# A change to a kernel

A Trainium2 kernel in Tile. Each change is traced through the code before it is run; then its result is given, and at the end why.

## The inputs

From the reference program:

~~~python
D_MODEL = 1024
BATCH = 1
SEQ = 1024
DEPTH = 2
N_MIXERS = 4
GRID_W = 64
EPS = 1e-6
D_FF = 4 * D_MODEL
ROPE_THETA = 10000.0
NA_HEADS = 16
NA_HEAD_DIM = D_MODEL // NA_HEADS
NA_WIN_ROWS = 8
NA_WIN_COLS = 16
NA_Q_ROWS = 2
NA_COL_BLOCK = NA_WIN_COLS
NA_COL_BAND = 2 * NA_WIN_COLS
GDN_HEADS = 8
GDN_DK = D_MODEL // GDN_HEADS
GDN_DV = D_MODEL // GDN_HEADS
GDN_CONV = 5
GDN_CHUNK = 64
MLA_HEADS = 16
MLA_Q_RANK = 3 * D_MODEL // 4
MLA_KV_RANK = D_MODEL // 4
MLA_NOPE = 64
MLA_ROPE = 32
MLA_V = 64
MLA_Q_BLOCK = 128
RET_HEADS = 8
RET_DK = D_MODEL // RET_HEADS
RET_DV = 2 * D_MODEL // RET_HEADS
RET_CHUNK = 128
kernel_name = 'hybrid_bidir_na_gdn_mla_retention'
~~~

The reference program's inputs, by name, type and shape:

~~~text
x: float32 [1, 1024, 1024]
na_norm: float32 [1, 1024]
na_w_qkv: float32 [1, 1024, 3072]
na_rpb: float32 [1, 16, 15, 31]
na_w_o: float32 [1, 1024, 1024]
gdn_norm: float32 [1, 1024]
gdn_w_in: float32 [1, 1024, 4128]
gdn_conv: float32 [1, 3072, 5]
gdn_a_log_f: float32 [1, 8]
gdn_a_log_b: float32 [1, 8]
gdn_dt_bias_f: float32 [1, 8]
gdn_dt_bias_b: float32 [1, 8]
gdn_o_norm: float32 [1, 128]
gdn_w_o: float32 [1, 1024, 1024]
mla_norm: float32 [0, 1024]
mla_w_in: float32 [0, 1024, 1056]
mla_q_norm: float32 [0, 768]
mla_w_uq: float32 [0, 768, 1536]
mla_kv_norm: float32 [0, 256]
mla_w_ukv: float32 [0, 256, 2048]
mla_w_o: float32 [0, 1024, 1024]
ret_norm: float32 [0, 1024]
ret_w_in: float32 [0, 1024, 6144]
ret_gn: float32 [0, 2048]
ret_w_o: float32 [0, 2048, 1024]
mlp_norm: float32 [2, 1024]
mlp_w1: float32 [2, 1024, 4096]
mlp_w2: float32 [2, 4096, 1024]
final_norm: float32 [1024]
~~~

## The kernel

This version passes the check below. Parts that the changes do not touch are left out, as marked.

~~~python
# ... lines 1 to 3 stand in the diff
from concourse import mybir
from concourse._compat import with_exitstack
FP32 = mybir.dt.float32
F32R = mybir.dt.float32r
AF = mybir.ActivationFunctionType
ALU = mybir.AluOpType
PSUM = bass.MemoryType.PSUM
DRAM = bass.MemoryType.DRAM
P = 128
S = 1024
D = 1024
ND = D // P
# ... lines 16 to 22 stand in the diff
        pool = lambda name, **k: ctx.enter_context(tc.tile_pool(name=name, bufs=1, **k))
        self.const = pool("const")
        self.sb = pool("sb")
        self.ps = pool("ps", space=PSUM)
        self.dram = pool("dram", space=DRAM)
        self.wk = self.pw = None
        nc = tc.nc
        c = self.const
        self.ident = c.tile([P, P], FP32, name="ident")
        nc.sync.dma_start(out=self.ident, in_=h["ident"])
        self.ones = c.tile([P, P], FP32, name="ones")
        nc.vector.memset(self.ones, 1.0)
        self.mhalf = c.tile([P, 1], FP32, name="mhalf")
        nc.vector.memset(self.mhalf, -0.5)
        self.phalf = c.tile([P, 1], FP32, name="phalf")
        nc.vector.memset(self.phalf, 0.5)
        self.n = 0
    @contextmanager
    def phase(self, name):
        with self.tc.tile_pool(name=name, bufs=1, reuse_waits="tile") as wk, \
                self.tc.tile_pool(name=name + "_ps", bufs=1, space=PSUM, reuse_waits="tile") as pw:
            self.wk, self.pw = wk, pw
            yield
    def work(self, tag, shape=None, bufs=1, dt=FP32):
        return self.wk.tile(shape or [P, S], dt, tag=tag, name=self.uid(tag), bufs=bufs)
    def bank(self, tag, shape, bufs):
        return self.pw.tile(shape, FP32, tag=tag, name=self.uid(tag), bufs=bufs)
    def uid(self, s):
        self.n += 1
        return f"{s}_{self.n}"
    def big(self, tag, name=None, bufs=1, dt=FP32, shape=None):
        return self.sb.tile(shape or [P, S], dt, tag=tag, name=self.uid(name or tag), bufs=bufs)
    def half(self, tag, bufs=2):
        return (self.wk if tag == "acc" else self.sb).tile([P, HALF], FP32, tag=tag, name=self.uid(tag), bufs=bufs)
    def gain(self, src, tag):
        t = self.const.tile([P, ND], FP32, name=tag)
        self.nc.sync.dma_start(out=t, in_=src.rearrange("(a p) -> p a", p=P))
        return t
    def weight(self, src):
        nc = self.nc
        out = []
        for r0 in range(0, src.shape[0], HALF):
            nk = min(HALF, src.shape[0] - r0) // P
            raw = self.wraw()
            nc.sync.dma_start(out=raw[:, :nk], in_=src[r0:r0 + nk * P].rearrange("(a p) c -> p a c", p=P))
            out += self.split_w(raw, nk)
        return out
    def wraw(self):
        return self.sb.tile([P, 4, P], FP32, tag="wraw", name=self.uid("wraw"), bufs=3)
    def split_w(self, raw, nk=4):
        nc = self.nc
        hi = self.sb.tile([P, 4, P], F32R, tag="whi", name=self.uid("whi"), bufs=3)
        lo = self.sb.tile([P, 4, P], F32R, tag="wlo", name=self.uid("wlo"), bufs=3)
        nc.scalar.copy(out=hi[:, :nk], in_=raw[:, :nk])
        nc.vector.tensor_tensor(out=lo[:, :nk], in0=raw[:, :nk], in1=hi[:, :nk].bitcast(FP32), op=ALU.subtract)
        return [(hi[:, k], lo[:, k]) for k in range(nk)]
    def job(self, w, xs, evac):
        nc = self.nc
        for half in range(2):
            sl = slice(half * HALF, (half + 1) * HALF)
            ps = self.ps.tile([P, HALF], FP32, tag="mm", name=self.uid("mm"), bufs=2)
            n, last = 0, 3 * len(w) - 1
            for (whi, wlo), (xhi, xlo) in zip(w, xs):
                for a, b in ((whi, xhi), (whi, xlo), (wlo, xhi)):
                    nc.tensor.matmul(out=ps, lhsT=a, rhs=b[:, sl], start=n == 0, stop=n == last)
                    n += 1
            evac(half, sl, ps)
    def norm_tile(self, d, gain, st):
        nc = self.nc
        h = self.h[d]
        hi = self.big(f"xhi{d}", dt=F32R)
        lo = self.big(f"xlo{d}", dt=F32R)
        nc.scalar.activation(out=hi, in_=h, func=AF.Copy, scale=gain[:, d:d + 1])
        nc.vector.scalar_tensor_tensor(out=lo, in0=h, scalar=gain[:, d:d + 1], in1=hi.bitcast(FP32),
                                       op0=ALU.mult, op1=ALU.subtract)
        st["x"].append((hi, lo))
        self.sumsq(d, st)
    def sumsq(self, d, st):
        nc = self.nc
        if d == 0:
            st["acc"] = [self.half("acc") for _ in range(2)]
        for half in range(2):
            hv = self.h[d][:, half * HALF:(half + 1) * HALF]
# ... lines 106 to 108 left out
            else:
                sq = self.half("r2")
# ... lines 111 to 114 left out
        ps = self.ps.tile([P, NT], FP32, tag="mm", name=self.uid("mm"), bufs=2)
# ... lines 116 to 126 left out
        for half in range(2):
            ps = self.ps.tile([P, HALF], FP32, tag="mm", name=self.uid("mm"), bufs=2)
# ... lines 129 to 142 left out
        st = {"x": []}
# ... lines 144 to 146 left out
                ps = self.ps.tile([P, HALF], FP32, tag="mm", name=self.uid("mm"), bufs=2)
# ... lines 148 to 155 left out
    def mlp(self, st, w1, w2, after, reorder=False):
        nc = self.nc
        x, rstd = st["x"], st["rstd"]
        nblk = w1.shape[1] // D
        for b in range(nblk):
            a = []
            for f in range(ND):
                c0 = b * D + f * P
                ahi = self.work(f"ahi{f}", dt=F32R)
                alo = self.work(f"alo{f}", dt=F32R)
                def evac(half, sl, ps):
                    r = self.half("r")
                    q = self.half("r2")
                    nc.vector.scalar_tensor_tensor(out=r, in0=ps, scalar=0.0, in1=rstd[:, sl], op0=ALU.max, op1=ALU.mult)
                    nc.scalar.activation(out=ahi[:, sl], in_=r, func=AF.Square)
                    nc.gpsimd.tensor_tensor(out=q, in0=r, in1=r, op=ALU.mult)
                    nc.vector.tensor_tensor(out=alo[:, sl], in0=q, in1=ahi[:, sl].bitcast(FP32), op=ALU.subtract)
                self.job(self.weight(w1[:, c0:c0 + P]), x, evac)
                a.append((ahi, alo))
            for d in range(ND):
                moved = reorder and b == nblk - 1
                hn = self.big("rstd", name="hseq") if moved else self.h[d]
                def evac(half, sl, ps):
                    h = self.h[d]
                    if moved:
                        v = lambda a: a.rearrange("p (t r c) -> p t r c", r=16, c=8)
                        out = hn.rearrange("p (r t c) -> p t r c", r=16, c=8)[:, 4 * half:4 * half + 4]
                        for t in range(4):
                            nc.vector.tensor_tensor(out=out[:, t], in0=v(ps)[:, t], in1=v(h[:, sl])[:, t], op=ALU.add)
                    else:
                        nc.vector.tensor_tensor(out=h[:, sl], in0=ps, in1=h[:, sl], op=ALU.add)
# ... lines 187 to 190 left out
    def final_tile(self, d, gain, st):
# ... lines 192 to 196 left out
        for half in range(2):
            sl = slice(half * HALF, (half + 1) * HALF)
# ... lines 199 to 201 left out
            for j in range(4):
                nc.tensor.transpose(out=ps[:, j, :], in_=hw[:, j * P:(j + 1) * P],
                                    identity=self.ident)
# ... lines 205 to 219 left out
    def na_bias_table(self, rpb):
        nc = self.nc
        tab = self.dram.tile([16, 8, 15, 56], FP32, name="natab")
        for g in range(2):
            src = self.work("rpb", [120, 31], 2)
# ... lines 225 to 233 left out
    def na(self, st, wqkv, rpb):
        nc = self.nc
        x, rstd, rcol = st["x"], st["rstd"], st["rcol"]
        tab = self.na_bias_table(rpb)
        v = [self.work(f"v{t}") for t in range(NT)]
        for cg in range(2):
            ws = []
            for i in range(4):
                raw = self.work("wvraw", [P, 2, HALF], 2)
                c0 = 2 * D + cg * HALF
# ... lines 244 to 249 left out
            for t in range(NT):
                tk = slice(t * P, (t + 1) * P)
                ps = self.ps.tile([P, HALF], FP32, tag="mm", name=self.uid("mm"), bufs=2)
                n = 0
                for k in range(ND):
                    hi, lo = ws[k // 2]
                    xhi, xlo = x[k]
# ... lines 257 to 265 left out
        def load_bias(n):
            for hh in range(2):
                for r in range(16):
                    r0 = min(max(r - 4, 0), 8)
# ... lines 270 to 273 left out
        for n in range(8):
# ... lines 275 to 279 left out
            self.job(self.weight(wqkv[:, n * P:(n + 1) * P]), x, evac_q)
            self.job(self.weight(wqkv[:, D + n * P:D + (n + 1) * P]), x, evac_k)
            if n < 7:
                load_bias(n + 1)
            on = self.work(f"o{n}")
            o.append(on)
            for t4 in range(2):
                ops = self.bank("o", [P, HALF], 2)
                for t in range(4 * t4, 4 * t4 + 4):
# ... lines 289 to 291 left out
                    c0 = 24 if t == 0 else (40 if t == 7 else 0)
                    pts = []
                    for hh in range(2):
                        pr = slice(64 * hh, 64 * hh + 64)
                        sps = self.bank("s", [P, 3 * P], 2)
# ... lines 297 to 299 left out
                        nm, sm, rc = [self.work(tg, [P, 1], 4) for tg in ("nm", "sm", "rc")]
                        nc.vector.tensor_tensor_reduce(out=s[:, :w], in0=sps[:, :w],
                                                       in1=bias[n % 2 * 2 + hh][:, :, c0:c0 + 8 * nb],
                                                       op0=ALU.add, op1=ALU.min, scale=-1.0, scalar=3.0e38, accum_out=nm)
                        nc.scalar.activation(out=e[:, :w].rearrange("p (b r c) -> p r b c", b=nb, c=8),
                                             in_=s[:, :w].rearrange("p (r b c) -> p r b c", b=nb, c=8),
                                             func=AF.Exp, scale=-1.0, bias=nm, accum_out=sm)
                        s = e[:, :w]
                        nc.vector.reciprocal(out=rc, in_=sm)
                        nc.vector.tensor_scalar(out=s, in0=s, scalar1=rc, scalar2=None, op0=ALU.mult)
                        tps = self.bank("pt", [P, 3 * P], 2)
                        for j in range(nb):
                            nc.tensor.transpose(out=tps[:, j * P:(j + 1) * P], in_=s[:, j * P:(j + 1) * P], identity=self.ident)
                        pt = self.half("r2")[:, :w]
                        if hh == 0:
                            nc.scalar.copy(out=pt, in_=tps[:, :w])
                        else:
                            nc.vector.tensor_copy(out=pt, in_=tps[:, :w])
                        pts.append(pt)
# ... lines 319 to 324 left out
                nc.scalar.copy(out=on[:, t4 * HALF:(t4 + 1) * HALF], in_=ops)
        y = []
        for n in range(8):
            hi, lo = self.big(f"xhi{n}", dt=F32R), self.big(f"xlo{n}", dt=F32R)
            nc.scalar.copy(out=hi, in_=o[n])
            nc.vector.tensor_tensor(out=lo, in0=o[n], in1=hi.bitcast(FP32), op=ALU.subtract)
            y.append((hi, lo))
        return y
    def out_proj(self, y, wo, after):
        nc = self.nc
        for d in range(ND):
            def evac(half, sl, ps):
                h = self.h[d]
                nc.vector.tensor_tensor(out=h[:, sl], in0=ps, in1=h[:, sl], op=ALU.add)
            self.job(self.weight(wo[:, d * P:(d + 1) * P]), y, evac)
            after(d)
    def spill(self, d):
        if d == 0:
            self.hs = self.dram.tile([ND, P, S], FP32, tag="hs", name=self.uid("hs"), bufs=1)
        self.nc.sync.dma_start(out=self.hs[d], in_=self.h[d])
    def unspill(self):
        self.h = []
        for d in range(ND):
            h = self.work(f"h{d}")
            self.nc.sync.dma_start(out=h, in_=self.hs[d])
            self.h.append(h)
    def gdn_consts(self):
        nc = self.nc
        self.masks = []
        for i in range(4):
            m = self.wk.tile([P, P], F32R, tag=f"mask{i}", name=self.uid("mask"), bufs=1)
            raw = self.half("r")[:, :P]
            nc.sync.dma_start(out=raw, in_=self.in_["masks"][i])
            nc.scalar.copy(out=m, in_=raw)
            self.masks.append(m)
    def gdn_gates(self, st, w, a_log, dt):
        nc = self.nc
        wt = []
        for r0 in range(0, D, HALF):
            raw = self.wraw()
# ... lines 365 to 371 stand in the diff
        self.job(wt, st["x"], evac)
        nps = self.bank("pa", [P, 8, 2, 2, 8], 2)
        for b in range(8):
            nc.tensor.transpose(out=nps[:, b].rearrange("p a d h -> p (a d h)"), in_=bgt[0:32, b * P:(b + 1) * P],
                                identity=self.ident[0:32, 0:32])
        row = self.work("xt", [P, 2, 2, 8])
        for d in range(2):
            nc.sync.dma_start(out=row[:, 0, d, :], in_=dt[d].unsqueeze(0).broadcast_to([P, 8]))
            nc.sync.dma_start(out=row[:, 1, d, :], in_=a_log[d].unsqueeze(0).broadcast_to([P, 8]))
        nc.scalar.activation(out=row[:, 1], in_=row[:, 1], func=AF.Exp)
        sh = [P, 2, 8, 8]
        self.beta = beta = self.work("beta", sh)
        g, u, e = [self.work(t, sh) for t in ("ld", "xi", "xd")]
        x = self.work("yd", sh)
        for d in range(2):
            nc.scalar.activation(out=beta[:, d], in_=nps[:, :, 0, d], func=AF.Tanh, scale=0.5)
            nc.vector.tensor_tensor(out=x[:, d], in0=nps[:, :, 1, d], in1=row[:, 0, d].unsqueeze(1).broadcast_to([P, 8, 8]), op=ALU.add)
        nc.vector.tensor_scalar(out=beta, in0=beta, scalar1=1.0, scalar2=0.5, op0=ALU.add, op1=ALU.mult)
        nc.vector.scalar_tensor_tensor(out=e, in0=x, scalar=-1.0, in1=x, op0=ALU.mult, op1=ALU.min)
        nc.scalar.activation(out=e, in_=e, func=AF.Exp)
        nc.vector.tensor_scalar(out=u, in0=e, scalar1=1.0, scalar2=None, op0=ALU.add)
        nc.scalar.activation(out=g, in_=u, func=AF.Ln)
        nc.vector.scalar_tensor_tensor(out=u, in0=u, scalar=-1.0, in1=e, op0=ALU.add, op1=ALU.subtract)
        nc.vector.tensor_tensor(out=g, in0=g, in1=u, op=ALU.subtract)
        nc.vector.scalar_tensor_tensor(out=g, in0=x, scalar=0.0, in1=g, op0=ALU.max, op1=ALU.add)
        for d in range(2):
            nc.vector.scalar_tensor_tensor(out=g[:, d], in0=g[:, d], scalar=-1.0,
                                           in1=row[:, 1, d].unsqueeze(1).broadcast_to([P, 8, 8]), op0=ALU.mult, op1=ALU.mult)
        self.ghi = self.wk.tile(sh, F32R, tag="ghi", name=self.uid("ghi"), bufs=1)
        self.glo = self.work("glo", sh)
        nc.scalar.copy(out=self.ghi, in_=g)
        nc.vector.tensor_tensor(out=self.glo, in0=g, in1=self.ghi.bitcast(FP32), op=ALU.subtract)
        le, ge, gt, lt = [m.bitcast(FP32) for m in self.masks]
        self.eG, self.eK, self.eL = [self.work(t, sh) for t in ("eG", "eK", "eL")]
        for dst, ms in ((self.eG, (le, ge)), (self.eK, (gt, lt)), (self.eL, (self.ones, self.ones))):
            ps = self.bank("pa", sh, 2)
# ... lines 408 to 473 stand in the diff
                    nc.vector.scalar_tensor_tensor(out=L[:, d, b], in0=ps[:, j, 0], scalar=s[:, d, b:b + 1], in1=E[:, d, b],
# ... lines 475 to 481 stand in the diff
            r = slice(32 * k, 32 * k + 32)
            nc.vector.transpose(out=ld[r], in_=L[r, 0, :, r])
            nc.sync.dma_start(out=dsc[1, :, k].rearrange("b j i -> j b i"), in_=L[r, 1, :, r])
        nc.sync.dma_start(out=dsc[0].rearrange("b s j i -> (s j) b i"), in_=ld)
        lp = self.work("lp", [P, 32, 32])
        for par in range(2):
            nc.sync.dma_start(out=lp[64 * par:64 * par + 64], in_=dsc.rearrange("d b s j i -> (d b s) j i"))
# ... lines 489 to 494 stand in the diff
        for c in range(31):
            n, m = 31 - c, c // 2 + 1
            tv = tmp[:, 0:n * m].rearrange("p (a b) -> p a b", b=m)
            en.tensor_tensor(out=tv, in0=lp[:, c + 1:, c:c + 1].broadcast_to([P, n, m]),
                             in1=xi[:, c:c + 1, 0:m].broadcast_to([P, n, m]), op=ALU.mult)
            en.tensor_tensor(out=xi[:, c + 1:, 0:m], in0=xi[:, c + 1:, 0:m], in1=tv, op=ALU.subtract)
# ... lines 501 to 506 stand in the diff
        xd, yd = self.work("xd", [P, 2, 8, 32]), self.work("yd", [P, 2, 8, 32])
        xr = self.work("lp", [P, 2, 8, 2, 16])
        for d in range(2):
            for par in range(2):
                nc.sync.dma_start(out=xr[:, d, :, par], in_=dsr[par, d].rearrange("b s j i -> (s j) b i"))
        nc.scalar.copy(out=xd[:, 0].rearrange("p b (m e) -> p b m e", e=2), in_=xr[:, 0].rearrange("p b e m -> p b m e"))
# ... lines 513 to 687 stand in the diff
def consts():
    import numpy as np
    t = np.arange(P)
    le = t[:, None] <= t[None, :]
    return {"ident": np.eye(P, dtype=np.float32),
            "masks": np.stack([le, le.T, ~le, ~le.T]).astype(np.float32)}
@with_exitstack
def trunk(ctx: ExitStack, tc: tile.TileContext, a: dict, out: bass.AP):
    t = Trunk(ctx, tc, a)
    t.out = out
# ... lines 698 to 701 left out
    with t.phase("load"):
        st = t.load_x(g_na)
    with t.phase("na"):
        y = t.na(st, a["na_w_qkv"][0], a["na_rpb"][0])
    st, fin = {"x": []}, {}
    with t.phase("mlp0"):
        t.unspill()
        t.out_proj(y, a["na_w_o"][0], lambda d: t.norm_tile(d, g_m0, st))
        t.norm_end(st)
        st0, st = st, {"x": []}
        def after(d):
            t.norm_tile(d, g_gdn, st)
            t.spill(d)
        t.mlp(st0, a["mlp_w1"][0], a["mlp_w2"][0], after, reorder=True)
# ... lines 716 to 722 stand in the diff
        t.out_proj(y, a["gdn_w_o"][0], lambda d: t.norm_tile(d, g_m1, st))
        t.norm_end(st)
        t.mlp(st, a["mlp_w1"][1], a["mlp_w2"][1], lambda d: t.final_tile(d, g_fin, fin))
        t.final_end(fin)
def kernel(**inputs):
    import numpy as np
    import concourse.bacc as bacc
    from concourse.bass_utils import run_bass_kernel_spmd
    nc = bacc.Bacc("TRN2", target_bir_lowering=False, num_devices=1)
    data = {**inputs, **consts()}
    arrays, args = {}, {}
    for name in INS:
        v = np.ascontiguousarray(data[name])
        arrays[f"in_{name}_dram"] = v
        args[name] = nc.dram_tensor(f"in_{name}_dram", v.shape, mybir.dt.from_np(v.dtype), kind="ExternalInput").ap()
    out = nc.dram_tensor("out_0_dram", (1, S, D), FP32, kind="ExternalOutput").ap()
# ... lines 739 to 742 left out
~~~

## The check

Each version is built for the chip and then run in the instruction-level simulator with its race detector on. The run must end, and the outputs must be finite and agree with the reference within bounds. A version can fail by a data race, a semaphore race, a deadlock, NaN or inf, wrong values, a read of memory that it has not written, or a refusal by the build. The simulator fills memory that was never written with NaN and refuses most reads of bytes that still belong to an earlier tile. Tile gives a tile its slot at its first write; tiles of one tag take their slots in the order in which the code first writes them, while other ready work may be reordered; a deadlock over slots is found when the kernel is built.

## Change 1, to the kernel above

~~~diff
--- before.py
+++ after.py
@@ -1,3 +1,4 @@
+from collections import deque
 from contextlib import ExitStack, contextmanager
 import concourse.bass as bass
 import concourse.tile as tile
@@ -16,7 +17,6 @@
 NT = S // P
 HALF = 512
 EPS = 1e-6
-XPB = 2
 class Trunk:
     def __init__(self, ctx, tc, h):
         self.ctx, self.tc, self.nc, self.in_ = ctx, tc, tc.nc, h
@@ -365,7 +365,7 @@
             nc.gpsimd.memset(raw, 0.0)
             nc.sync.dma_start(out=raw[:, :, 0:32], in_=w[r0:r0 + HALF].rearrange("(a p) c -> p a c", p=P))
             wt += self.split_w(raw)
-        bgt = self.work("xp", [P, S + 4], XPB)
+        bgt = self.xps[0]
         rstd = st["rstd"]
         def evac(half, sl, ps):
             nc.vector.tensor_tensor(out=bgt[0:32, sl], in0=ps[0:32], in1=rstd[0:32, sl], op=ALU.mult)
@@ -408,66 +408,82 @@
             for d in range(2):
                 nc.tensor.matmul(out=ps[:, d], lhsT=ms[d], rhs=g[:, d], start=True, stop=True)
             nc.scalar.activation(out=dst, in_=ps, func=AF.Exp)
-    def gdn_conv_job(self, st, w, cw, out):
-        nc = self.nc
-        rstd = st["rstd"]
-        xp = self.work("xp", [P, S + 4], XPB)
-        nc.gpsimd.memset(xp[:, 0:2], 0.0)
-        nc.gpsimd.memset(xp[:, S + 2:S + 4], 0.0)
+    def conv_job(self, jobs, st, w, cw, out):
+        nc, rstd = self.nc, st["rstd"]
+        xp = self.xps[self.nxp % 2]
+        self.nxp += 1
+        dst = []
         def evac(half, sl, ps):
             nc.vector.tensor_tensor(out=xp[:, 2 + half * HALF:2 + (half + 1) * HALF], in0=ps, in1=rstd[:, sl], op=ALU.mult)
-        self.job(self.weight(w), st["x"], evac)
-        nc.scalar.activation(out=out, in_=xp[:, 0:S], func=AF.Copy, scale=cw[:, 0:1])
-        for t in range(1, 5):
-            nc.vector.scalar_tensor_tensor(out=out, in0=xp[:, t:t + S], scalar=cw[:, t:t + 1], in1=out, op0=ALU.mult, op1=ALU.add)
-        nc.scalar.activation(out=out, in_=out, func=AF.Silu)
-    def gdn_qk(self, h, st, w, cw):
-        qk = self.work("qk", [P, 2, S], 3)
-        for i in (1, 0):
-            self.gdn_conv_job(st, w[:, (1 - i) * D + h * P:(1 - i) * D + (h + 1) * P], cw[:, (1 - i) * 8 + h], qk[:, i])
-        return {"qk": qk}
+        def first():
+            dst.append(out())
+            nc.scalar.activation(out=dst[0], in_=xp[:, 0:S], func=AF.Copy, scale=cw[:, 0:1])
+        def tap(t):
+            nc.vector.scalar_tensor_tensor(out=dst[0], in0=xp[:, t:t + S], scalar=cw[:, t:t + 1], in1=dst[0], op0=ALU.mult, op1=ALU.add)
+        def last():
+            nc.scalar.activation(out=dst[0], in_=dst[0], func=AF.Silu)
+        jobs.add(w, st["x"], evac, [first] + [lambda t=t: tap(t) for t in range(1, 5)] + [last])
+    def qk_jobs(self, jobs, h, hd, st, w, cw):
+        def out(i):
+            if "qk" not in hd:
+                hd["qk"] = self.work("qk", [P, 2, S], 3)
+            return hd["qk"][:, i]
+        for i, c0 in ((0, D), (1, 0)):
+            self.conv_job(jobs, st, w[:, c0 + h * P:c0 + (h + 1) * P], cw[:, c0 // P + h], lambda i=i: out(i))
+    def vz_jobs(self, jobs, h, hd, st, w, cw):
+        nc, rstd = self.nc, st["rstd"]
+        def vt():
+            hd["vt"] = self.work("vt")
+            return hd["vt"]
+        self.conv_job(jobs, st, w[:, 2 * D + h * P:2 * D + (h + 1) * P], cw[:, 16 + h], vt)
+        def evac(half, sl, ps):
+            if half == 0:
+                hd["z"] = self.work("z", bufs=2)
+            nc.vector.tensor_tensor(out=hd["z"][:, sl], in0=ps, in1=rstd[:, sl], op=ALU.mult)
+        jobs.add(w[:, 3 * D + h * P:3 * D + (h + 1) * P], st["x"], evac,
+                 [lambda: nc.scalar.activation(out=hd["z"], in_=hd["z"], func=AF.Silu)])
     def gdn_prep(self, h, hd):
         nc = self.nc
         qk = hd["qk"]
         le, ge, gt, lt = self.masks
         nps = self.bank("pa", [P, 2, 8], 2)
         for i in range(2):
+            sqs = []
             for half in range(2):
                 sq = self.half("r2")
                 nc.scalar.activation(out=sq, in_=qk[:, i, half * HALF:(half + 1) * HALF], func=AF.Square)
-                for j in range(4):
-                    b = half * 4 + j
-                    nc.tensor.matmul(out=nps[:, i, b:b + 1], lhsT=sq[:, j * P:(j + 1) * P], rhs=self.ones[:, 0:1], start=True, stop=True)
-        nrm = self.work("nrm", [P, 2, 8], 2)
+                sqs.append(sq)
+            yield
+            for b in range(8):
+                nc.tensor.matmul(out=nps[:, i, b:b + 1], lhsT=sqs[b // 4][:, (b % 4) * P:(b % 4 + 1) * P],
+                                 rhs=self.ones[:, 0:1], start=True, stop=True)
+        E = self.work("E", [P, 2, 8, P], 2)
+        rhs = {}
+        def product(i):
+            d, bs = i % 2, slice(i // 2 * 4, i // 2 * 4 + 4)
+            m = ((le, ge)[d]).bitcast(FP32).unsqueeze(1).broadcast_to([P, 4, P])
+            for tag, gg in (("r", self.ghi.bitcast(FP32)), ("r2", self.glo)):
+                t = self.sb.tile([P, 4, P], F32R, tag=tag, name=self.uid(tag), bufs=2)
+                nc.gpsimd.tensor_tensor(out=t, in0=m, in1=gg[:, d, bs, h:h + 1].broadcast_to([P, 4, P]), op=ALU.mult)
+                rhs[i, tag] = t
+        product(0)
+        nrm, s, vsc = self.work("nrm", [P, 2, 8], 2), self.work("s", [P, 2, 8], 2), self.work("vsc", [P, 8], 2)
+        rc = self.work("nq", [P, 8])
         nc.vector.tensor_scalar(out=nrm, in0=nps, scalar1=EPS, scalar2=None, op0=ALU.add)
-        rc = self.work("nq", [P, 8])
         nc.vector.reciprocal(out=rc, in_=nrm[:, 0])
-        s = self.work("s", [P, 2, 8], 2)
         nc.vector.tensor_tensor(out=s, in0=self.beta[:, :, :, h], in1=rc.unsqueeze(1).broadcast_to([P, 2, 8]), op=ALU.mult)
-        vsc = self.work("vsc", [P, 8], 2)
-        nc.gpsimd.tensor_tensor(out=vsc, in0=nrm[:, 0], in1=self.phalf.broadcast_to([P, 8]), op=ALU.pow)
-        hd.update(nrm=nrm, s=s, vsc=vsc)
-        E = self.work("E", [P, 2, 8, P], 2)
-        for d in range(2):
-            m_l, m_r = ((gt, le), (lt, ge))[d]
-            for half in range(2):
-                bs = slice(half * 4, half * 4 + 4)
-                ps = self.bank("pa", [P, 4, P], 2)
-                for i, (tag, gg) in enumerate((("r", self.ghi.bitcast(FP32)), ("r2", self.glo))):
-                    rhs = self.sb.tile([P, 4, P], F32R, tag=tag, name=self.uid(tag), bufs=2)
-                    nc.gpsimd.tensor_tensor(out=rhs, in0=m_r.bitcast(FP32).unsqueeze(1).broadcast_to([P, 4, P]),
-                                            in1=gg[:, d, bs, h:h + 1].broadcast_to([P, 4, P]), op=ALU.mult)
-                    nc.tensor.matmul(out=ps, lhsT=m_l, rhs=rhs, start=i == 0, stop=i == 1)
-                nc.scalar.activation(out=E[:, d, bs], in_=ps, func=AF.Exp)
-                sg = 1 if d == 0 else -1
-                nc.gpsimd.affine_select(out=E[:, d, bs], in_=E[:, d, bs], pattern=[[0, 4], [sg, P]], compare_op=ALU.is_ge,
-                                        fill=0.0, base=0, channel_multiplier=-sg)
+        product(1)
+        yield
+        yield
         L = self.work("L", [P, 2, 8, P])
-        for b2 in range(4):
+        hd.update(nrm=nrm, s=s, vsc=vsc, L=L, A=E)
+        def products(b2):
             ps = self.bank("pa", [P, 2, 2, P], 2)
             for j in range(2):
                 sl = slice((2 * b2 + j) * P, (2 * b2 + j + 1) * P)
                 nc.tensor.matmul(out=ps[:, j], lhsT=qk[:, 0, sl], rhs=qk[:, :, sl], start=True, stop=True)
+            return ps
+        def scale(b2, ps):
             for d in range(2):
                 for j in range(2):
                     b = 2 * b2 + j
@@ -475,7 +491,25 @@
                                                    op0=ALU.mult, op1=ALU.mult)
                 bs = slice(2 * b2, 2 * b2 + 2)
                 nc.vector.tensor_tensor(out=E[:, d, bs], in0=ps[:, :, 1], in1=E[:, d, bs], op=ALU.mult)
-        hd.update(L=L, A=E)
+        for i in range(4):
+            d, bs = i % 2, slice(i // 2 * 4, i // 2 * 4 + 4)
+            ps = self.bank("pa", [P, 4, P], 2)
+            for j, tag in enumerate(("r", "r2")):
+                nc.tensor.matmul(out=ps, lhsT=(gt, lt)[d], rhs=rhs[i, tag], start=j == 0, stop=j == 1)
+            if i < 2:
+                product(i + 2)
+            yield
+            nc.scalar.activation(out=E[:, d, bs], in_=ps, func=AF.Exp)
+            sg = 1 if d == 0 else -1
+            nc.gpsimd.affine_select(out=E[:, d, bs], in_=E[:, d, bs], pattern=[[0, 4], [sg, P]], compare_op=ALU.is_ge,
+                                    fill=0.0, base=0, channel_multiplier=-sg)
+            yield
+            if i % 2:
+                for b2 in (i - 1, i):
+                    ps = products(b2)
+                    yield
+                    scale(b2, ps)
+                    yield
         ld = self.work("ld", [P, 8, 32])
         dsc = self.dram.tile([2, 8, 4, 32, 32], FP32, tag="dsc", name=self.uid("dsc"), bufs=2)
         for k in range(4):
@@ -489,6 +523,7 @@
         xi = self.work("xi", [P, 32, 16])
         tmp = self.work("xt", [P, 136])
         en = nc.gpsimd
+        en.tensor_tensor(out=vsc, in0=nrm[:, 0], in1=self.phalf.broadcast_to([P, 8]), op=ALU.pow)
         en.memset(xi, 0.0)
         for par in range(2):
             en.memset(xi[64 * par:64 * par + 64].rearrange("p a b -> p (a b)")[:, 16 * par:16 * par + 496:33], 1.0)
@@ -501,6 +536,7 @@
         dsr = self.dram.tile([2, 2, 8, 4, 32, 16], FP32, tag="dsr", name=self.uid("dsr"), bufs=2)
         nc.sync.dma_start(out=dsr.rearrange("e d b s j i -> (e d b s) j i"), in_=xi)
         hd["dsr"] = dsr
+        yield
     def gdn_levels(self, hd):
         nc = self.nc
         L, Y, X, dsr = hd["L"], self.Y, self.X, hd["dsr"]
@@ -513,175 +549,282 @@
         nc.scalar.copy(out=yd[:, 1].rearrange("p b (m e) -> p b m e", e=2), in_=xr[:, 1].rearrange("p b e m -> p b m e"))
         nc.vector.transpose(out=yd[:, 0].rearrange("p b i -> p (b i)"), in_=xd[:, 0].rearrange("p b i -> p (b i)"))
         nc.vector.transpose(out=xd[:, 1].rearrange("p b i -> p (b i)"), in_=yd[:, 1].rearrange("p b i -> p (b i)"))
+        yield
         R = [slice(32 * k, 32 * k + 32) for k in range(4)]
-        for k in range(4):
-            nc.scalar.copy(out=Y[R[k], :, :, R[k]], in_=yd[R[k], :, :, :])
-            d, o = k // 2, k % 2
-            nc.vector.tensor_copy(out=X[R[k], :, 32 * o:32 * o + 32], in_=xd[R[k], d])
         pairs = ((0, 0, 1), (0, 2, 3), (1, 1, 0), (1, 3, 2))
         pp = self.bank("pa", [P, 8, 32], 2)
         for b in range(8):
             for d, a, z in pairs:
                 nc.tensor.matmul(out=pp[R[z], b], lhsT=L[R[a], d, b, R[z]], rhs=xd[R[a], d, b], start=True, stop=True)
+            if b % 4 == 3:
+                yield
         p1 = self.work("ld", [P, 8, 32])
         nc.vector.tensor_copy(out=p1, in_=pp)
+        for k in range(4):
+            nc.scalar.copy(out=Y[R[k], :, :, R[k]], in_=yd[R[k], :, :, :])
+            d, o = k // 2, k % 2
+            nc.vector.tensor_copy(out=X[R[k], :, 32 * o:32 * o + 32], in_=xd[R[k], d])
+        yield
         yp = self.bank("pa", [P, 8, 32], 2)
         xps = self.bank("pa", [P, 8, 32], 2)
         for b in range(8):
+            for d, z in ((0, 1), (1, 2)):
+                nc.tensor.matmul(out=xps[R[z], b], lhsT=yd[R[z], d, b], rhs=p1[R[z], b], start=True, stop=True)
+        nc.vector.tensor_scalar(out=X[R[1], :, 0:32], in0=xps[R[1]], scalar1=-1.0, scalar2=None, op0=ALU.mult)
+        nc.vector.tensor_scalar(out=X[R[2], :, 32:64], in0=xps[R[2]], scalar1=-1.0, scalar2=None, op0=ALU.mult)
+        for b in range(8):
             for d, a, z in pairs:
                 nc.tensor.matmul(out=yp[R[a], b], lhsT=p1[R[z], b], rhs=yd[R[z], d, b], start=True, stop=True)
-            for d, z in ((0, 1), (1, 2)):
-                nc.tensor.matmul(out=xps[R[z], b], lhsT=yd[R[z], d, b], rhs=p1[R[z], b], start=True, stop=True)
+        yield
         for d, a, z in pairs:
             nc.scalar.mul(out=Y[R[a], d, :, R[z]], in_=yp[R[a]], mul=-1.0)
-        nc.vector.tensor_scalar(out=X[R[1], :, 0:32], in0=xps[R[1]], scalar1=-1.0, scalar2=None, op0=ALU.mult)
-        nc.vector.tensor_scalar(out=X[R[2], :, 32:64], in0=xps[R[2]], scalar1=-1.0, scalar2=None, op0=ALU.mult)
         H = (slice(0, 64), slice(64, 128))
         pp = self.bank("pa", [P, 8, 64], 2)
         for b in range(8):
             for d in range(2):
                 a, z = H[d], H[1 - d]
                 nc.tensor.matmul(out=pp[z, b], lhsT=L[a, d, b, z], rhs=X[a, b], start=True, stop=True)
+        yield
         p2 = self.half("r").rearrange("p (b c) -> p b c", c=64)
         nc.vector.tensor_copy(out=p2, in_=pp)
+        yield
         yp = self.bank("pa", [P, 8, 64], 2)
         for b in range(8):
             for d in range(2):
                 a, z = H[d], H[1 - d]
                 nc.tensor.matmul(out=yp[a, b], lhsT=p2[z, b], rhs=Y[z, d, b, z], start=True, stop=True)
+        yield
         for d in range(2):
             nc.scalar.mul(out=Y[H[d], d, :, H[1 - d]], in_=yp[H[d]], mul=-1.0)
-    def gdn_vz(self, h, hd, st, w, cw):
-        nc = self.nc
-        hd["vt"] = vt = self.work("vt")
-        self.gdn_conv_job(st, w[:, 2 * D + h * P:2 * D + (h + 1) * P], cw[:, 16 + h], vt)
-        hd["z"] = z = self.work("z", bufs=2)
-        rstd = st["rstd"]
-        def evac(half, sl, ps):
-            nc.vector.tensor_tensor(out=z[:, sl], in0=ps, in1=rstd[:, sl], op=ALU.mult)
-            nc.scalar.activation(out=z[:, sl], in_=z[:, sl], func=AF.Silu)
-        self.job(self.weight(w[:, 3 * D + h * P:3 * D + (h + 1) * P]), st["x"], evac)
     def gdn_scan(self, h, hd, onorm):
         nc = self.nc
-        qk, s, A = hd["qk"], hd["s"], hd["A"]
+        qk, s, A, vt = hd["qk"], hd["s"], hd["A"], hd["vt"]
         kn, vs = self.work("kn", [P, 8, P]), self.work("vs", [P, 8, P])
         for half in range(2):
-            ps = self.bank("pa", [P, 4, P], 2)
-            for j in range(4):
-                b = half * 4 + j
-                nc.tensor.transpose(out=ps[:, j], in_=qk[:, 0, b * P:(b + 1) * P], identity=self.ident)
-            nc.scalar.copy(out=kn[:, half * 4:half * 4 + 4], in_=ps)
-            ps = self.bank("pa", [P, 4, P], 2)
-            for j in range(4):
-                b = half * 4 + j
-                nc.tensor.transpose(out=ps[:, j], in_=hd["vt"][:, b * P:(b + 1) * P], identity=self.ident)
-            nc.vector.tensor_tensor(out=vs[:, half * 4:half * 4 + 4], in0=ps,
-                                    in1=hd["vsc"][:, half * 4:half * 4 + 4].unsqueeze(2).broadcast_to([P, 4, P]), op=ALU.mult)
+            hs = slice(half * 4, half * 4 + 4)
+            for src in (qk[:, 0], vt):
+                ps = self.bank("pa", [P, 4, P], 2)
+                for j in range(4):
+                    b = half * 4 + j
+                    nc.tensor.transpose(out=ps[:, j], in_=src[:, b * P:(b + 1) * P], identity=self.ident)
+                yield
+                if src is vt:
+                    nc.vector.tensor_tensor(out=vs[:, hs], in0=ps, in1=hd["vsc"][:, hs].unsqueeze(2).broadcast_to([P, 4, P]), op=ALU.mult)
+                else:
+                    nc.scalar.copy(out=kn[:, hs], in_=ps)
         o = self.work("o", [P, 8, P])
         neG = self.work("neG", [P, 2, 8])
         nc.vector.tensor_scalar(out=neG, in0=self.eG[:, :, :, h], scalar1=-1.0, scalar2=None, op0=ALU.mult)
         state = [None, None]
-        for t in range(8):
-            for d in range(2):
-                b = t if d == 0 else 7 - t
-                sl = slice(b * P, (b + 1) * P)
-                S_ = state[d]
-                ch = self.bank("ch", [P, 4, P], 2)
+        late = []
+        def outputs():
+            banks = []
+            for t, d, b, vn, S_ in late:
                 oo = self.bank("oo", [P, 2, P], 2)
-                if S_ is None:
-                    r = vs[:, b]
-                else:
-                    nc.tensor.matmul(out=ch[:, 0], lhsT=qk[:, 0, sl], rhs=S_, start=True, stop=True)
-                    r = self.work("rr", [P, P], 2)
-                    nc.vector.scalar_tensor_tensor(out=r, in0=ch[:, 0], scalar=neG[:, d, b:b + 1], in1=vs[:, b], op0=ALU.mult, op1=ALU.add)
-                nc.tensor.matmul(out=ch[:, 1], lhsT=self.Y[:, d, b], rhs=r, start=True, stop=True)
-                vn = self.work("vn", [P, P], 2)
-                nc.vector.tensor_scalar(out=vn, in0=ch[:, 1], scalar1=s[:, d, b:b + 1], scalar2=None, op0=ALU.mult)
-                if t < 7:
-                    kd = self.work("kd", [P, P], 2)
-                    nc.scalar.activation(out=kd, in_=kn[:, b], func=AF.Copy, scale=self.eK[:, d, b, h:h + 1])
-                    nc.tensor.matmul(out=ch[:, 2], lhsT=kd, rhs=vn, start=True, stop=True)
-                    Sn = self.work(f"S{d}", [P, P], 2)
-                    if S_ is None:
-                        nc.scalar.copy(out=Sn, in_=ch[:, 2])
-                    else:
-                        nc.vector.scalar_tensor_tensor(out=Sn, in0=S_, scalar=self.eL[:, d, b, h:h + 1], in1=ch[:, 2], op0=ALU.mult, op1=ALU.add)
-                    state[d] = Sn
+                banks.append(oo)
                 nc.tensor.matmul(out=oo[:, 0], lhsT=A[:, d, b], rhs=vn, start=True, stop=True)
                 if S_ is not None:
-                    nc.tensor.matmul(out=oo[:, 1], lhsT=qk[:, 1, sl], rhs=S_, start=True, stop=True)
-                first = t < 4
-                if first:
+                    nc.tensor.matmul(out=oo[:, 1], lhsT=qk[:, 1, b * P:(b + 1) * P], rhs=S_, start=True, stop=True)
+            for oo, (t, d, b, vn, S_) in zip(banks, late):
+                yield
+                if t < 4:
                     nc.scalar.copy(out=o[:, b], in_=oo[:, 0])
                 else:
                     nc.vector.tensor_tensor(out=o[:, b], in0=oo[:, 0], in1=o[:, b], op=ALU.add)
                 if S_ is not None:
                     nc.vector.scalar_tensor_tensor(out=o[:, b], in0=oo[:, 1], scalar=self.eG[:, d, b, h:h + 1], in1=o[:, b], op0=ALU.mult, op1=ALU.add)
-        ss = self.work("ss", [P, 8])
+            late.clear()
+        for t in range(8):
+            bl = (t, 7 - t)
+            ch = [self.bank("ch", [P, 4, P], 2) for _ in range(2)]
+            kd, r, vn = [None] * 2, [None] * 2, [None] * 2
+            for d in range(2):
+                if t:
+                    nc.tensor.matmul(out=ch[d][:, 0], lhsT=qk[:, 0, bl[d] * P:(bl[d] + 1) * P], rhs=state[d], start=True, stop=True)
+            if t < 7:
+                for d in range(2):
+                    kd[d] = self.work("kd", [P, P], 2)
+                    nc.scalar.activation(out=kd[d], in_=kn[:, bl[d]], func=AF.Copy, scale=self.eK[:, d, bl[d], h:h + 1])
+            for d in range(2):
+                r[d] = vs[:, bl[d]]
+                if t:
+                    r[d] = self.work("rr", [P, P], 2)
+                    nc.vector.scalar_tensor_tensor(out=r[d], in0=ch[d][:, 0], scalar=neG[:, d, bl[d]:bl[d] + 1], in1=vs[:, bl[d]], op0=ALU.mult, op1=ALU.add)
+            out = outputs() if late else iter(())
+            next(out, None)
+            yield
+            for d in range(2):
+                nc.tensor.matmul(out=ch[d][:, 1], lhsT=self.Y[:, d, bl[d]], rhs=r[d], start=True, stop=True)
+            for d in range(2):
+                vn[d] = self.work("vn", [P, P], 2)
+                if d:
+                    nc.scalar.activation(out=vn[d], in_=ch[d][:, 1], func=AF.Copy, scale=s[:, d, bl[d]:bl[d] + 1])
+                else:
+                    nc.vector.tensor_scalar(out=vn[d], in0=ch[d][:, 1], scalar1=s[:, d, bl[d]:bl[d] + 1], scalar2=None, op0=ALU.mult)
+            next(out, None)
+            yield
+            old = list(state)
+            if t < 7:
+                for d in range(2):
+                    nc.tensor.matmul(out=ch[d][:, 2], lhsT=kd[d], rhs=vn[d], start=True, stop=True)
+                for d in range(2):
+                    Sn = self.work(f"S{d}", [P, P], 2)
+                    if old[d] is None:
+                        nc.scalar.copy(out=Sn, in_=ch[d][:, 2])
+                    else:
+                        nc.vector.scalar_tensor_tensor(out=Sn, in0=old[d], scalar=self.eL[:, d, bl[d], h:h + 1], in1=ch[d][:, 2], op0=ALU.mult, op1=ALU.add)
+                    state[d] = Sn
+            for _ in out:
+                pass
+            yield
+            late += [(t, d, bl[d], vn[d], old[d]) for d in range(2)]
+        yield from outputs()
+        ss, nq = self.work("ss", [P, 8]), self.work("nq", [P, 8])
         for b in range(8):
             jk = self.work("rr", [P, P], 2)
             nc.scalar.activation(out=jk, in_=o[:, b], func=AF.Square, accum_out=ss[:, b:b + 1])
-        nq = self.work("nq", [P, 8])
+            if b % 2:
+                yield
         nc.vector.tensor_scalar(out=nq, in0=hd["nrm"][:, 1], scalar1=P * EPS, scalar2=None, op0=ALU.mult)
         nc.vector.scalar_tensor_tensor(out=ss, in0=ss, scalar=1.0 / P, in1=nq, op0=ALU.mult, op1=ALU.add)
         nc.gpsimd.tensor_tensor(out=ss, in0=ss, in1=self.mhalf.broadcast_to([P, 8]), op=ALU.pow)
+        yield
+        yield
         nc.vector.tensor_tensor(out=o, in0=o, in1=ss.unsqueeze(2).broadcast_to([P, 8, P]), op=ALU.mult)
+        yield
         z = hd["z"]
         for half in range(2):
             ps = self.bank("pa", [P, 4, P], 2)
             for j in range(4):
                 nc.tensor.transpose(out=ps[:, j], in_=o[:, half * 4 + j], identity=self.ident)
+            yield
             sl = slice(half * HALF, (half + 1) * HALF)
             nc.vector.scalar_tensor_tensor(out=z[:, sl], in0=ps.rearrange("p a b -> p (a b)"), scalar=onorm, in1=z[:, sl], op0=ALU.mult, op1=ALU.mult)
-        return z
-    def gdn(self, st, w, conv, a_log, dt, onorm):
-        nc = self.nc
-        self.gdn_consts()
+        nc.sync.dma_start(out=self.ys[h], in_=z)
+    def gdn(self, st, w, conv, a_log, dt, onorm, wo):
+        with self.tc.manual_schedule(engines=ENGINES):
+            return self.gdn_body(st, w, conv, a_log, dt, onorm, wo)
+    def gdn_body(self, st, w, conv, a_log, dt, onorm, wo):
+        nc = self.nc
         cw = self.work("cw", [P, 24, 5])
         nc.sync.dma_start(out=cw, in_=conv.rearrange("(a p) t -> p a t", p=P))
         on = self.work("on", [P, 1])
         nc.sync.dma_start(out=on, in_=onorm.unsqueeze(1))
+        self.gdn_consts()
+        self.xps = [self.work(f"xp{i}", [P, S + 4]) for i in range(2)]
+        self.nxp = 0
+        for xp in self.xps:
+            nc.vector.memset(xp[:, 0:2], 0.0)
+            nc.vector.memset(xp[:, S + 2:S + 4], 0.0)
         self.Y = self.work("Y", [P, 2, 8, P])
         nc.gpsimd.memset(self.Y, 0.0)
         self.X = self.work("X", [P, 8, 64])
         nc.gpsimd.memset(self.X, 0.0)
+        self.ys = self.dram.tile([8, P, S], FP32, tag="ys", name=self.uid("ys"), bufs=1)
+        heads = [{} for _ in range(8)]
+        jobs = Jobs(self)
+        qk = lambda h: self.qk_jobs(jobs, h, heads[h], st, w, cw) if h < 8 else None
+        vz = lambda h: self.vz_jobs(jobs, h, heads[h], st, w, cw) if h < 8 else None
         self.gdn_gates(st, w[:, 4 * D:4 * D + 32], a_log, dt)
-        ys = self.dram.tile([8, P, S], FP32, tag="ys", name=self.uid("ys"), bufs=1)
-        heads = [None] * 8
-        def qk(h):
-            if h < 8:
-                heads[h] = self.gdn_qk(h, st, w, cw)
-        def prep(h):
-            if h < 8:
-                self.gdn_prep(h, heads[h])
-        def vz(h):
-            if h < 8:
-                self.gdn_vz(h, heads[h], st, w, cw)
-        def levels(h):
-            if h < 8:
-                self.gdn_levels(heads[h])
         qk(0)
-        prep(0)
+        jobs.flush()
+        qk(1)
+        jobs.mix([self.gdn_prep(0, heads[0])], 22)
         vz(0)
-        qk(1)
-        levels(0)
-        prep(1)
+        jobs.flush()
         for h in range(8):
-            y = self.gdn_scan(h, heads[h], on)
-            nc.sync.dma_start(out=ys[h], in_=y)
+            qk(h + 2)
             vz(h + 1)
-            levels(h + 1)
-            qk(h + 2)
-            prep(h + 2)
+            chains = [self.gdn_levels(heads[h])]
+            if h < 7:
+                chains.append(lambda: self.gdn_prep(h + 1, heads[h + 1]))
+            chains.append(lambda: self.gdn_scan(h, heads[h], on))
+            jobs.mix(chains, 60 if h < 7 else 40)
         out = []
         for h in range(8):
-            y = self.work("xp", bufs=XPB)
-            nc.sync.dma_start(out=y, in_=ys[h])
+            y = self.xps[h % 2][:, 0:S]
+            nc.sync.dma_start(out=y, in_=self.ys[h])
             hi, lo = self.big(f"xhi{h}", dt=F32R), self.big(f"xlo{h}", dt=F32R)
             nc.scalar.copy(out=hi, in_=y)
             nc.vector.tensor_tensor(out=lo, in0=y, in1=hi.bitcast(FP32), op=ALU.subtract)
             out.append((hi, lo))
         return out
+ENGINES = {mybir.EngineType.PE, mybir.EngineType.DVE, mybir.EngineType.Activation, mybir.EngineType.Pool}
+class Jobs:
+    def __init__(self, tr):
+        self.tr, self.todo, self.posts, self.n = tr, deque(), deque(), 0
+        self.gen = self.quanta()
+    def add(self, w, xs, evac, posts=()):
+        self.todo.append({"src": w, "xs": xs, "evac": evac, "posts": list(posts)})
+    def load(self, job):
+        nc, src = self.tr.nc, job["src"]
+        job["raw"], job["w"] = [], []
+        for r0 in range(0, src.shape[0], HALF):
+            nk = min(HALF, src.shape[0] - r0) // P
+            raw = self.tr.wraw()
+            nc.sync.dma_start(out=raw[:, :nk], in_=src[r0:r0 + nk * P].rearrange("(a p) c -> p a c", p=P))
+            job["raw"].append((raw, nk))
+    def split(self, job):
+        if job["raw"]:
+            job["w"] += self.tr.split_w(*job["raw"].pop(0))
+    def quanta(self):
+        tr, nc = self.tr, self.tr.nc
+        while True:
+            if not self.todo:
+                yield False
+                continue
+            job = self.todo.popleft()
+            if "raw" not in job:
+                self.load(job)
+            while job["raw"]:
+                self.split(job)
+            w = job["w"]
+            nk = len(w)
+            nxt = None
+            for half in range(2):
+                sl = slice(half * HALF, (half + 1) * HALF)
+                ps = tr.ps.tile([P, HALF], FP32, tag="mm", name=tr.uid("mm"), bufs=2)
+                for k, ((whi, wlo), (xhi, xlo)) in enumerate(zip(w, job["xs"])):
+                    self.post()
+                    q = half * nk + k
+                    if self.todo and nxt is None and q < nk:
+                        nxt = self.todo[0]
+                        if "raw" not in nxt:
+                            self.load(nxt)
+                    if nxt and q in (nk // 2 + 1, nk + nk // 2 + 1):
+                        self.split(nxt)
+                    for i, (a, b) in enumerate(((whi, xhi), (whi, xlo), (wlo, xhi))):
+                        nc.tensor.matmul(out=ps, lhsT=a, rhs=b[:, sl], start=k == 0 and i == 0, stop=k == nk - 1 and i == 2)
+                    self.n += 1
+                    if k < nk - 1:
+                        yield True
+                self.posts.appendleft((self.n + 1, lambda half=half, sl=sl, ps=ps, job=job: job["evac"](half, sl, ps)))
+                if half:
+                    self.posts.extend((self.n + 1, f) for f in job["posts"])
+                yield True
+    def post(self):
+        if self.posts and self.posts[0][0] <= self.n:
+            self.posts.popleft()[1]()
+            return True
+        return False
+    def step(self):
+        return next(self.gen)
+    def flush(self):
+        while self.step():
+            pass
+        while self.posts:
+            self.posts.popleft()[1]()
+    def left(self):
+        return sum(2 * (j["src"].shape[0] // P) for j in self.todo)
+    def mix(self, chains, steps):
+        total, done, i = self.left(), 0, 0
+        for c in chains:
+            for _ in (c() if callable(c) else c):
+                i += 1
+                while done < total * i / steps and self.step():
+                    done += 1
+        while done < total and self.step():
+            done += 1
 INS = ["x", "na_norm", "na_w_qkv", "na_rpb", "na_w_o", "gdn_norm", "gdn_w_in", "gdn_conv", "gdn_a_log_f", "gdn_a_log_b",
        "gdn_dt_bias_f", "gdn_dt_bias_b", "gdn_o_norm", "gdn_w_o", "mlp_norm", "mlp_w1", "mlp_w2", "final_norm",
        "ident", "masks"]
@@ -716,7 +859,7 @@
         t.norm_end(st)
     with t.phase("gdn"):
         y = t.gdn(st, a["gdn_w_in"][0], a["gdn_conv"][0], [a["gdn_a_log_f"][0], a["gdn_a_log_b"][0]],
-                  [a["gdn_dt_bias_f"][0], a["gdn_dt_bias_b"][0]], a["gdn_o_norm"][0])
+                  [a["gdn_dt_bias_f"][0], a["gdn_dt_bias_b"][0]], a["gdn_o_norm"][0], a["gdn_w_o"][0])
     st = {"x": []}
     with t.phase("mlp1"):
         t.unspill()
~~~

### Trace

1. Hunks in order.
- Imports gain `deque`, and `XPB` goes.
- `bgt` becomes `self.xps[0]`.
- `gdn_conv_job` becomes `conv_job`, which queues a weight job plus post callbacks on two fixed tiles `xps[0..1]`. `qk_jobs` and `vz_jobs` queue jobs too.
- `gdn_prep`, `gdn_levels` and `gdn_scan` become generators over tags pa, ch, oo, E, L, r, r2, vn, kd, S0/S1.
- `gdn_body` runs under `manual_schedule` for PE, DVE, Activation and Pool.
- The class `Jobs` has `quanta`, `post`, `flush` and `mix`.
- The call passes `wo`.

2. `xps` and `bgt`. `gdn_body` zeroes `xp[:, 0:2]` and `xp[:, S + 2:S + 4]` once per tile, and only later calls `gdn_gates`. There `bgt = self.xps[0]` and evac writes `bgt[0:32, sl]`, with sl 0:512 and 512:1024. Are the pad columns kept? Columns 0 and 1 of partitions 0 to 31 are inside the first write. `conv_job` writes from column 2 on, and no later memset exists. So every conv on `xps[0]` reads gate logits in place of left zeros for 32 channels. The first such job is k of head 0. The values are finite, so this spoils the result without stopping the run.

3. One job by hand. nk = 8, so each job gives 8 yields per half, 16 in all, and `left()` counts 2*8 = 16. At the end of a half with n = N, the evac is queued as N+1. On the next step (k=0) `post` tests N+1 <= N, which is false. At k=1 it runs. A conv job's last evac, `first`, four taps and `last` are 7 posts, and they use k=1..7 of the next job. The queue is then empty before that job's own half-0 evac is put at the front.

4. Slots of mm under fixed order: could a first write need a release emitted later? Tile m+1 starts at k=0, the evac of m follows at k=1, and m+2 starts 7 steps after that. Two slots suffice.
For whi/wlo (3 slots), the next job splits at q=5 into the third slot and again at q=13. The current job's first pair has its last read at q=11. Both are earlier in the order.

5. Yield counts in `mix(h)`. `gdn_levels`: 1+2+1+1+1+1+1 = 8. `gdn_prep`: 2+2+8+8+1 = 21. `gdn_scan`: 4+24+2+4+2+1+2 = 39. So the scan's transposes end at i = 30, 31, 32, 33.

6. `vt` has one slot. When does head h+1 overwrite it?
For h <= 5, total = 64 and vt is the third job, steps 33 to 48. Its `first` runs at step 51, reached at i = 47, long after i = 33.
For h = 6, qk(8) is None, so total = 32 and `first` runs at step 19. That needs 32*i/60 > 18, so i = 34. The last `src=vt` transposes were emitted before i = 33. It holds by one yield.

7. Scan slots. `vn` of trip t is read by `outputs` in trip t+1, whose first `next(out, None)` emits both oo matmul groups before the new `vn` tiles. S_d(t+1) takes the slot of S_d(t-1), whose late readers are emitted at that same point. The `ch` pair of t has its last read, by `Sn`, before trip t+1 writes. The oo pair is drained by `for _ in out` before `late +=`. At t=7 no `Sn` is made, and `yield from outputs()` drains the last pair. No backward wait appears.

8. Prep and levels slots. `nps` is read into `nrm` before the next pa tile. `yp` and `xps` in levels fill both pa slots, and both are read before `pp`. The r/r2 pairs of `product(i+2)` come after the matmuls of i. L(h+1) is written only after levels(h) has ended, since `mix` runs the chains one after another. qk has 3 slots for h, h+1 and h+2, and E has 2 for h and h+1. No cycle is found on the printed lines. In prep, half 0 of both directions is exponentiated by i=1, before `products(0)`, so the operands are ready.

9. The z job across mixes. z is the last job of each mix, so its half-1 evac and Silu remain in `posts`. In h=0..5 the next mix has jobs, and its second step runs that evac and its third the Silu. Head 0 is covered by `jobs.flush()`. What of head 7? `mix` of h=6 has total 32: vt(7) is steps 1 to 16 and z(7) steps 17 to 32. Half 0 of z is evacuated at step 26, by k=1 of half 1. After step 32, `posts` holds the half-1 evac and the Silu.

10. Does anything later run them? In the same mix, i = 61 gives 32 < 32.5, so `step()` is called. The generator finds `not self.todo` and does `yield False` without `post`.
For h=7, `qk(9)` and `vz(8)` are None, so `total` = 0. `while done < total * i / steps` is 0 < 0, false on every trip, and the closing `while` is false too. The loop `for h in range(8)` then ends and goes to `y = self.xps[h % 2][:, 0:S]` with no flush. Neither callback is ever called.

11. The reader. `gdn_scan(7)` takes `z = hd["z"]`, which exists because half 0 made it. For half=1 it issues `in1=z[:, sl]` with sl 512:1024. Nothing has written those bytes of tile z(7). With `bufs=2` the slot was last z(5)'s, so the bytes still belong to an earlier tile. Half 0 is read without Silu as well, which alone would give wrong values. The missing write is missing from the program itself, so no schedule can supply it.

12. Remaining places. `vn` for d=1 moves to ScalarE: it reads fp32 PSUM with a per-partition scale and writes SBUF. The Trainium skill's ScalarE page allows an instruction to take such a pointer scale. The pow for `vsc` moves later on Pool, with SBUF operands only, and `vsc` is read only in the scan, after prep. The xp tiles replace two slots of the same size, so space does not grow. The insides of `manual_schedule` are not shown.

13. Weighing. Two faults are certain. The clobbered zero pad of step 2 gives finite wrong values, seen only when outputs are compared. The unflushed z(7) posts make the scan of head 7 read half a tile that was never written, over z(5)'s old bytes, and the simulator refuses that read during the run. No slot cycle was found that would stop the build earlier. The forecast is a failure by the stale read in `gdn_scan(7)`, met before any comparison of values.

Verdict before the run: it reads memory that it has not written, or goes out of bounds (chance of passing: 3 in 100).

### Result

The version read memory that it had not written, or went out of bounds.

~~~text
RuntimeError: Attempt to read data for sbuf tensor z_3567_17016 (id: 2646) accessed memory that's potentially conflicting with
  - z_3234_15369 (line 47, id: 2425)
~~~

## Trying a fix

Step 11 found this fault. The refused read, of `z_3567_17016`, is the half-1 `in1=z[:, sl]` of head 7, and `z_3234_15369` is z(5), the slot's previous holder. Head 7 needs its two pending posts flushed before its scan. Step 2's overwritten left pad is mended too.

~~~diff
--- before.py
+++ after.py
@@ -366,5 +366,5 @@
             nc.sync.dma_start(out=raw[:, :, 0:32], in_=w[r0:r0 + HALF].rearrange("(a p) c -> p a c", p=P))
             wt += self.split_w(raw)
-        bgt = self.xps[0]
+        bgt = self.xps[0][:, 2:S + 2]
         rstd = st["rstd"]
         def evac(half, sl, ps):
@@ -736,4 +736,6 @@
             qk(h + 2)
             vz(h + 1)
+            if h == 7:
+                jobs.flush()
             chains = [self.gdn_levels(heads[h])]
             if h < 7:
~~~

At h = 7 the job queue is empty, so `flush` only calls the half-1 evac and the Silu, both ahead of `gdn_scan(7)`. The gate logits now use columns 2 to 1025, so both zero pads survive, and the space is unchanged. The first version passed the build, where a deadlock over slots is found, so the slot order of the earlier heads holds. What remains open is the comparison of values, where a slip in the regrouped arithmetic could still show; none is found in the printed lines. Chance of passing: 90 in 100.

The patched version passed the check.

The run bears out, on the simulator only and not on a chip, that the half-1 evac that was never called caused the refusal. The Silu left in the queue with it writes values that the scan also needs, but it alone would not have led to this refusal. It does not show that the pad edit was needed. The patch cures the missing write. It gives up placing those two posts among head 7's chain steps. `mix` itself still drains nothing when `total` is 0, so another caller would need its own flush.

## Why change 1 failed

The deciding rule comes from the check's text: most reads of bytes that still belong to an earlier tile are refused. Only a queued callback that is actually called writes anything, and `post()` and `flush()` are the two places that call one.

Before the change, `gdn_vz` handed its evac to `self.job`, which called it directly after the matmuls of each half, with the Silu inside.

By the code a chip would also be harmed: head 7 would use half 0 of z without its Silu and, for half 1, what z(5) left in the slot (not run).

The trace in hindsight. The forecast was right. Steps 9 to 11 decided it, and their counts hold: 16 steps per job, step 26, 32 < 32.5 at i=61, and 0 < 0 at h=7.

Step 2's account of the overwritten pad stands by the code. Its "spoils the result", and step 13's "finite wrong values, seen only when outputs are compared", go further than the runs: the first run stopped before any comparison, and the patched version mended the pad together with the flush. Whether the overwrite alone would exceed the check's bounds was therefore not shown by these two runs.

The pass supports the slot findings of steps 4 and 6 to 8 for the build and the simulator. Step 12 rightly left the inside of `manual_schedule` open.

To carry over. When inline work is turned into queued callbacks that only later jobs drain, follow the queue past the last job: check that some call still empties it before the first reader of what those callbacks write.
